# A change to a kernel

A Trainium2 kernel in Tile. Each change is traced through the code before it is run; then its result is given, and at the end why.

## The inputs

From the reference program:

~~~python
D_MODEL = 1024
BATCH = 1
SEQ = 512
DEPTH = 2
GRID_W = 64
CTX_LEN = 256
HEAD_DIM = 64
NA_HEADS = 6
NA_WIN_R = 8
NA_WIN_C = 16
SG_GROUPS = 4
SG_CHUNK = 128
GQA_Q_HEADS = 6
GQA_KV_HEADS = 2
Q_BLOCK = 128
ROPE_THETA = 10000.0
D_A = NA_HEADS * HEAD_DIM
D_B = SG_GROUPS * HEAD_DIM
D_C = GQA_Q_HEADS * HEAD_DIM
D_MIX = D_A + D_B + D_C
D_KV_C = GQA_KV_HEADS * HEAD_DIM
IN_SIZES = (D_A, D_A, D_A, 2 * D_B, D_C, D_KV_C, D_KV_C)
D_IN = 3 * D_A + 2 * D_B + D_C + 2 * D_KV_C
D_FF = int(math.ceil(8 * D_MODEL / 3 / 256)) * 256
N_MOD = 6
ALPHA = (2 * DEPTH) ** 0.25
BETA = (8 * DEPTH) ** -0.25
LN_EPS = 1e-6
kernel_name = "hybrid_na_sgmlp_gqa_deepnorm_prefix"
_drawn_inputs = setup_inputs
def setup_inputs(seed: int = 0) -> dict:
    key = jax.random.key(seed)
    ks = jax.random.split(key, 24)
    n = jax.random.normal
    f = jnp.float32
    return {
        "x": n(ks[0], (BATCH, SEQ, D_MODEL), f),
        "c": n(ks[1], (BATCH, D_MODEL), f),
        "ctx": n(ks[2], (BATCH, CTX_LEN, D_MODEL), f),
        "c_ctx": n(ks[3], (D_MODEL,), f),
        "w_mod": n(ks[4], (DEPTH, D_MODEL, N_MOD * D_MODEL), f) * (0.5 * D_MODEL ** -0.5),
        "b_mod": n(ks[5], (DEPTH, N_MOD * D_MODEL), f) * 0.02,
        "w_in": n(ks[6], (DEPTH, D_MODEL, D_IN), f) * D_MODEL ** -0.5,
        "rpb": n(ks[7], (DEPTH, NA_HEADS, 2 * NA_WIN_R - 1, 2 * NA_WIN_C - 1), f) * 0.02,
        "w_s": n(ks[8], (DEPTH, SG_GROUPS, SG_CHUNK, SG_CHUNK), f) * SG_CHUNK ** -0.5,
        "b_s": n(ks[9], (DEPTH, SG_GROUPS, SG_CHUNK), f) * 0.02,
        "g_sgu": 1.0 + 0.02 * n(ks[10], (DEPTH, D_B), f),
        "g_q": 1.0 + 0.02 * n(ks[11], (DEPTH, HEAD_DIM), f),
        "g_k": 1.0 + 0.02 * n(ks[12], (DEPTH, HEAD_DIM), f),
        "g_out": 1.0 + 0.02 * n(ks[13], (DEPTH, D_MIX), f),
        "w_o": n(ks[14], (DEPTH, D_MIX, D_MODEL), f) * (D_MIX ** -0.5 * BETA),
        "ln1_g": 1.0 + 0.02 * n(ks[15], (DEPTH, D_MODEL), f),
        "ln1_b": 0.02 * n(ks[16], (DEPTH, D_MODEL), f),
        "w_ffn_in": n(ks[17], (DEPTH, D_MODEL, 2 * D_FF), f) * D_MODEL ** -0.5,
        "w_ffn_out": n(ks[18], (DEPTH, D_FF, D_MODEL), f) * (D_FF ** -0.5 * BETA),
        "ln2_g": 1.0 + 0.02 * n(ks[19], (DEPTH, D_MODEL), f),
        "ln2_b": 0.02 * n(ks[20], (DEPTH, D_MODEL), f),
    }
def setup_inputs(seed=0):
    import zlib
    import numpy as np
    out = dict(_drawn_inputs(seed))
    spreads = {}
    factors = {'b_mod': 3.26, 'rpb': 8.0, 'b_s': 8.0, 'g_sgu': 8.0, 'g_q': 8.0, 'g_k': 8.0, 'g_out': 8.0}
    for name, (base, spread) in spreads.items():
        noise = np.random.default_rng([zlib.crc32(name.encode()), seed]).standard_normal(out[name].shape)
        drawn = base * np.exp(spread * noise) if base else spread * noise
        out[name] = jnp.asarray(drawn.astype(out[name].dtype))
    for name, factor in factors.items():
        out[name] = (out[name] * factor).astype(out[name].dtype)
    return out
~~~

## The kernel

This version passes the check below. Parts that the changes do not touch are left out, as marked.

~~~python
import heapq
from contextlib import ExitStack
import numpy as np
import concourse.bass as bass
import concourse.tile as tile
from concourse import mybir
from concourse._compat import with_exitstack
from concourse.masks import make_identity
F32 = mybir.dt.float32
F32R = mybir.dt.float32r
AF = mybir.ActivationFunctionType
ALU = mybir.AluOpType
AX = mybir.AxisListType
PSUM = bass.MemoryType.PSUM
DRAM = bass.MemoryType.DRAM
P = 128
D = 1024
KC = D // P
SEQ = 512
CTX = 256
TOK = SEQ + CTX
NT = TOK // P
NL = SEQ // P
ROWS = 8
COLS = 64
HD = 64
NH = 6
DFF = 2816
NFF = DFF // P
DEPTH = 2
ALPHA = (2 * DEPTH) ** 0.25
EPS = 1e-6
BIG = 1e30
WIN = 256
SPAN = 48 * ROWS
DCP = 63
QA, KA, VA, ZU, ZV, QC, KCOL, VC = 0, 384, 768, 1152, 1408, 1664, 2048, 2176
def head_perm():
    d = np.arange(HD).reshape(2, 2, 16)
    return d.transpose(1, 0, 2).reshape(-1)
# ... lines 41 to 57 left out
N_IN_PIECES = 9
def rope_tables():
    t = np.arange(SEQ)
    f = np.float32
    inv = (1.0 / (f(10000.0) ** (np.arange(16, dtype=f) / f(16)))).astype(f)
    row = (t // COLS).astype(f)
    col = (t % COLS).astype(f)
    ang = np.stack([row[:, None] * inv, col[:, None] * inv], axis=1).astype(f)
    cos = np.cos(ang.astype(np.float64)).astype(f).reshape(SEQ, 32)
    sin = np.sin(ang.astype(np.float64)).astype(f).reshape(SEQ, 32)
    c2 = np.concatenate([cos, cos], axis=1).reshape(NL, P, HD).transpose(1, 0, 2)
    s2 = np.concatenate([sin, -sin], axis=1).reshape(NL, P, HD).transpose(1, 0, 2)
    return np.ascontiguousarray(c2), np.ascontiguousarray(s2)
def window_masks():
    m = np.zeros((3, P, WIN), np.float32)
    for v, (cq0, ck0) in enumerate(((48, 32), (16, 8), (0, 0))):
        cq = cq0 + np.arange(P) // ROWS
        ck = ck0 + np.arange(WIN) // ROWS
        cs = np.clip(cq - 8, 0, COLS - 16)
        ok = (ck[None, :] >= cs[:, None]) & (ck[None, :] < cs[:, None] + 16)
        m[v] = np.where(ok, 0.0, BIG)
    return np.ascontiguousarray(m.transpose(1, 0, 2))
def lay_out(i):
    a = {k: np.asarray(v) for k, v in i.items()}
    L = DEPTH
# ... lines 83 to 113 left out
def bcast_rows(ap, n):
    return bass.AP(tensor=ap.tensor, offset=ap.offset, ap=[[0, P], [1, n]])
class Sched:
    def __init__(self):
        self.t, self.heap, self.n, self.inside, self.polls = 0.0, [], 0, False, []
    def at(self, when, fn):
        heapq.heappush(self.heap, (when, self.n, fn))
        self.n += 1
    def spawn(self, gen, delay=0.0):
        def step():
            d = next(gen, None)
            if d is not None:
                self.at(self.t + d, step)
        self.at(self.t + delay, step)
    def flush(self):
        if self.inside:
            return
        self.inside = True
        for p in self.polls:
            p()
        while self.heap and self.heap[0][0] <= self.t:
            heapq.heappop(self.heap)[2]()
        self.inside = False
    def tick(self, d):
        self.t += d
        self.flush()
    def wait(self, ready):
        while not ready():
            assert self.heap
            self.t = max(self.t, self.heap[0][0])
            self.flush()
    def drain(self):
        self.wait(lambda: not self.heap)
@with_exitstack
def tile_backbone(ctx: ExitStack, tc: tile.TileContext, io, out):
    nc = tc.nc
    ctx.enter_context(tc.manual_schedule())
    sd = Sched()
    def pool(es, name, bufs=1, side=None, space=None):
        kw = dict(name=name, bufs=bufs)
        if side:
            kw["side"] = side
        if space is not None:
            kw["space"] = space
        if space != DRAM:
            kw["reuse_waits"] = "tile"
        return es.enter_context(tc.tile_pool(**kw))
    base = pool(ctx, "base")
    small = pool(ctx, "small", 6)
    dram = pool(ctx, "dram", 1, space=DRAM)
    rawp = pool(ctx, "rawp", 2)
    wap = pool(ctx, "wap", 1)
    ident = base.tile([P, P], F32, name="ident")
    make_identity(nc, ident)
    identr = base.tile([P, P], F32R, name="identr")
    nc.vector.tensor_copy(out=identr, in_=ident)
    mhalf = base.tile([P, 8], F32, name="mhalf")
    nc.gpsimd.memset(mhalf, -0.5)
    modT = [base.tile([P, 2, 4, KC], F32, name=f"modT{l}") for l in range(DEPTH)]
    gout = base.tile([P, DEPTH, KC], F32, name="gout")
    bs = base.tile([P, DEPTH, 4], F32, name="bs")
    cc = base.tile([P, 2, KC], F32, name="cc")
    cs = base.tile([P, KC, 32], F32, name="cs")
    wsT = base.tile([P, 4, P], F32, name="wsT")
    gsg = base.tile([P, 256], F32, name="gsg")
    SH1, SC1, SH2, SC2 = range(4)
    g_dram = dram.tile([DEPTH, 2, 2, D], F32, name="g_dram")
    e_dram = dram.tile([ROWS, DEPTH * NH, DCP, ROWS], F32, name="e_dram")
    t_dram = dram.tile([P, DEPTH * NH, SPAN], F32, name="t_dram")
    x_dram = dram.tile([SEQ, D], F32, name="x_dram")
    hp = pool(ctx, "hT")
    xh = hp.tile([P, KC, SEQ], F32R, name="xh")
    xl = hp.tile([P, KC, SEQ], F32R, name="xl")
    ch = hp.tile([P, KC, CTX], F32R, name="ch")
    cl_ = hp.tile([P, KC, CTX], F32R, name="cl")
    ps = {}
    def open_ps():
        ps["es"] = ExitStack()
        ps["acc"] = pool(ps["es"], "acc", 4, space=PSUM)
        ps["big"] = pool(ps["es"], "big", 2, space=PSUM)
    def acc(name, dt=F32):
        return ps["acc"].tile([P, 512], dt, tag="acc", name=name)
    def big(name, dt=F32):
        return ps["big"].tile([P, 1024], dt, tag="big", name=name)
    def copy_act(o, i, scale=1.0):
        nc.scalar.activation(out=o, in_=i, func=AF.Copy, scale=scale)
    def sub(e, o, a, b):
        e.tensor_tensor(out=o, in0=a, in1=b, op=ALU.subtract)
    class Stream:
        def __init__(self):
            self.items, self.raws, self.done, self.live = [], {}, {}, {}
            self.lp = self.cp = 0
            self.dma_t = 0.0
            self.wb = None
            self.free = {"a": 1, "b": 0}
            self.fast = False
            self.next_t = 0.0
            self.in_phase = True
            self.between = None
            self.mods = {}
            self.gate = {}
        def open_b(self):
            self.es = ExitStack()
            self.wb = pool(self.es, "wbp", 2)
            self.free["b"] = 2
        def close_b(self):
            assert "b" not in self.live.values()
            self.es.close()
            self.free["b"] = 0
        def load(self, ahead=2):
            while self.lp < len(self.items) and self.lp < self.cp + ahead:
                key, src = self.items[self.lp]
                raw = rawp.tile([P, 2048], F32, tag="raw", name="raw")
                dst = raw
                if key[0] == "out":
                    dst = raw.rearrange("p (i n) -> p i n", i=2)
                nc.sync.dma_start(out=dst, in_=src)
                self.dma_t = max(self.dma_t, sd.t + 2.0) + 2.8
                self.raws[key] = (raw, self.dma_t)
                self.lp += 1
        def poll(self, force=False):
            while self.cp < len(self.items):
                key, _ = self.items[self.cp]
                if key not in self.raws:
                    self.load()
                raw, ready = self.raws[key]
                if not force and (ready > sd.t or self.next_t > sd.t):
                    return
                if key[0] == "mod":
                    if key[1:3] not in self.mods:
                        assert not force, key
                        return
                    self.cp += 1
                    self.mods[key[1:3]](raw)
                    self.done[key] = True
                else:
                    b_ok = self.free["b"] and not (key[0] == "o" and self.in_phase)
                    slot = "a" if self.free["a"] else ("b" if b_ok else None)
                    if slot is None:
                        assert not force, key
                        return
                    self.cp += 1
                    self.split(key, raw, slot)
                del self.raws[key]
                self.load()
                if force:
                    return
        def split(self, key, raw, slot):
            self.free[slot] -= 1
            w = (wap if slot == "a" else self.wb).tile([P, 2, 2048], F32R, tag="w", name="w")
            for i in range(2):
                s = slice(1024 * i, 1024 * (i + 1))
                copy_act(w[:, 0, s], raw[:, s])
                e = nc.vector if self.fast or i == 0 else nc.gpsimd
                sub(e, w[:, 1, s], raw[:, s], w[:, 0, s].bitcast(F32))
                if self.between:
                    self.between(i)
# ... lines 271 to 273 left out
        def get(self, *key):
            while key not in self.done:
                self.poll(force=True)
            w = self.done[key]
            return w[:, 0, :], w[:, 1, :]
        def release(self, *key):
            self.free[self.live.pop(key)] += 1
            del self.done[key]
        def finish_mods(self):
            while self.cp < len(self.items) and self.items[self.cp][0][0] == "mod":
                self.poll(force=True)
    st = Stream()
    IN_ORDER = (2, 3, 1, 0, 6, 7, 8, 5, 4)
    def mod_items(l, grp):
        return [(("mod", l, grp, k), io["w_mod"][l, k * P:(k + 1) * P, grp * 2048:(grp + 1) * 2048]) for k in range(KC)]
# ... lines 289 to 313 left out
    def rstd_of(var, n, scale=1.0):
        y = small.tile([P, 4, 8], F32, tag="nw", name="nw")
# ... lines 316 to 330 left out
    def rstd_pool(var, n, scale=1.0):
        y = small.tile([P, 2, 8], F32, tag="pw", name="pw")
        v, r = y[:, 0, 0:n], y[:, 1, 0:n]
        nc.gpsimd.tensor_scalar(out=v, in0=var, scalar1=scale, scalar2=EPS, op0=ALU.mult, op1=ALU.add)
        nc.gpsimd.tensor_tensor(out=r, in0=v, in1=mhalf[:, 0:n], op=ALU.pow)
        return r
    def stats(src, mv, width=D):
        n = max(1, width // 512)
        w = width // n
        s6 = small.tile([P, 2, 6], F32, tag="st", name="st")
        for i in range(n):
            nc.vector.bn_stats(out=s6[:, i, :], in_=src[:, i * w:(i + 1) * w])
        nc.vector.bn_aggr(out=mv, in_=s6[:, 0:n, :].rearrange("p a b -> p (a b)"))
    def make_mod(l, grp, pl, finish, bank):
        state = {"k": 0}
        def step(raw):
            k = state["k"]
            if k == 0:
                state["ps"] = bank("mod_ps")
                state["bm"] = pl.tile([P, 512], F32, tag="bm", name="bm")
                nc.gpsimd.dma_start(out=state["bm"], in_=io["b_mod"][l, grp])
            mp = state["ps"]
            for j in range(4):
                nc.tensor.matmul(
                    mp[32 * j:32 * j + 32, :], lhsT=cs[:, k, :], rhs=raw[:, j * 512:(j + 1) * 512],
                    start=(k == 0), stop=(k == KC - 1),
                )
            sd.t += 0.92
            state["k"] += 1
            if k == KC - 1:
                rows = pl.tile([P, 512], F32, tag="rows", name="rows")
                nc.vector.tensor_tensor(out=rows, in0=mp, in1=state["bm"], op=ALU.add)
                sd.spawn(tail(rows), 0.8)
        def tail(rows):
            kinds = (((SH1, 0.0), (SC1, 1.0)), (0, (SH2, 0.0)), ((SC2, 1.0), 1))[grp]
            tp = acc("mod_tp")
            for i in range(4):
                nc.tensor.transpose(tp[:, i * P:(i + 1) * P], rows[:, i * P:(i + 1) * P], ident)
            yield 0.5
            tv = tp.rearrange("p (i j q) -> p j i q", i=4, j=4)
            for half, kd in enumerate(kinds):
                for s in range(2):
                    if isinstance(kd, tuple):
                        nc.vector.tensor_scalar(
                            out=modT[l][:, s, kd[0], :].rearrange("p (j i) -> p j i", j=2),
                            in0=tv[:, 2 * half:2 * half + 2, :, s], scalar1=kd[1], scalar2=None, op0=ALU.add,
                        )
                    else:
                        for jj in range(2):
                            r = 32 * (2 * half + jj) + s
                            nc.gpsimd.dma_start(out=g_dram[l, kd, s:s + 1, jj * 512:(jj + 1) * 512], in_=rows[r:r + 1, :])
            finish()
        return step
    def split_h(tmp, hi, lo, e_hi, e_lo):
        if e_hi is nc.scalar:
            copy_act(hi, tmp)
        else:
            e_hi.tensor_copy(out=hi, in_=tmp)
        sub(e_lo, lo, tmp, hi.bitcast(F32))
    def ht_tile(t, k):
        if t < NL:
            return xh[:, k, t * P:(t + 1) * P], xl[:, k, t * P:(t + 1) * P]
        t -= NL
        return ch[:, k, t * P:(t + 1) * P], cl_[:, k, t * P:(t + 1) * P]
    def mm3(o, lhs, rhs, ks, cost):
        n = len(ks)
        for i, k in enumerate(ks):
            lh, ll = lhs(k)
            rh, rl = rhs(k)
            nc.tensor.matmul(o, lhsT=lh, rhs=rh, start=(i == 0), stop=False)
            nc.tensor.matmul(o, lhsT=lh, rhs=rl, start=False, stop=False)
            nc.tensor.matmul(o, lhsT=ll, rhs=rh, start=False, stop=(i == n - 1))
            sd.tick(3 * cost)
    def to_ht(l, t0, ns, sh, sc, pl):
        s = 1 if t0 >= NL else 0
        hh, hl = (ch, cl_) if s else (xh, xl)
        c0 = (t0 - NL if s else t0) * P
        for kk in range(KC // 2):
            tp = acc("tr_ps").rearrange("p (i j q) -> p i j q", i=2, j=2)
            tmp = pl.tile([P, 2, 2 * P], F32, tag="htmp", name="htmp")
# ... lines 411 to 415 left out
            for i in range(2):
                k = 2 * kk + i
                nc.scalar.activation(
                    out=tmp[:, i, :], in_=tp[:, i].rearrange("p a b -> p (a b)"), func=AF.Identity,
                    scale=modT[l][:, s, sc, k:k + 1], bias=modT[l][:, s, sh, k:k + 1],
                )
# ... lines 422 to 424 left out
    def norm_pair(xs, ns, rows, after):
        mv = small.tile([P, 2, 2], F32, tag="mv", name="mv")
# ... lines 427 to 449 left out
    def ln_rows(pl, src, tag, e=None):
        r = pl.tile([P, D], F32, tag=tag, name=tag)
        (e or nc.sync).dma_start(out=r, in_=bcast_rows(src, D))
        return r
# ... lines 454 to 457 left out
    lp = pool(late, "late0", 4)
# ... lines 459 to 461 left out
    nT = lp1.tile([P, KC, TOK], F32, name="nT")
    order0 = (4, 5, 0, 1, 2, 3)
    xs0 = {}
    for t in order0:
        xs0[t] = s1.tile([P, D], F32, tag=f"x{t}", name=f"x{t}")
        src = io["x"][t * P:(t + 1) * P, :] if t < NL else io["ctx"][(t - NL) * P:(t - NL + 1) * P, :]
# ... lines 468 to 471 left out
    def load_mod(k):
        raw = s1.tile([P, 2048], F32, tag=f"wm{k % 3}", name="wm")
        nc.sync.dma_start(out=raw, in_=io["w_mod"][0, k * P:(k + 1) * P, 0:2048])
        wm.append(raw)
# ... lines 476 to 480 left out
    def mod_step(k):
        step(wm[k])
        if k + 3 < KC:
            load_mod(k + 3)
    for j in range(0, NT, 2):
        pair = order0[j:j + 2]
        mv = small.tile([P, 2, 2], F32, tag="mv", name="mv")
# ... lines 488 to 503 left out
    sd.t = 34.0
    st.load()
    sd.t = 37.0
# ... lines 507 to 513 left out
    def modulate(s, c0, hh, hl, ks=range(KC)):
        d0 = 0 if s else c0
        for k in ks:
            tmp = lp.tile([P, 2 * P], F32, tag="htmp", name="htmp")
            src, scale, bias = nT[:, k, c0:c0 + CTX], modT[0][:, s, SC1, k:k + 1], modT[0][:, s, SH1, k:k + 1]
            nc.vector.tensor_scalar(out=tmp, in0=src, scalar1=scale, scalar2=bias, op0=ALU.mult, op1=ALU.add)
            hi, lo = hh[:, k, d0:d0 + CTX], hl[:, k, d0:d0 + CTX]
            nc.scalar.activation(out=hi, in_=src, func=AF.Identity, scale=scale, bias=bias)
            sub(nc.gpsimd if k % 2 else nc.vector, lo, tmp, hi.bitcast(F32))
# ... lines 523 to 526 left out
    def modulate_rest():
        for c0, t0 in ((0, 0), (CTX, 2)):
            modulate(0, c0, xh, xl)
            ready[t0] = ready[t0 + 1] = True
            yield 3.5
    sd.spawn(modulate_rest(), 2.0)
    def bias_windows():
        rp = io["rpb"]
        for rq in range(ROWS):
            src = bass.AP(tensor=rp.tensor, offset=rp.offset + 7 - rq, ap=[[DCP * 15, DEPTH * NH], [15, DCP], [1, ROWS]])
            nc.gpsimd.dma_start(out=e_dram[rq], in_=src)
            yield 1.5
        src = e_dram.rearrange("q h d k -> q h (d k)")
        for cq in range(16):
            s0 = (15 - cq) * ROWS
            nc.gpsimd.dma_start(out=t_dram[cq * ROWS:(cq + 1) * ROWS], in_=src[:, :, s0:s0 + SPAN])
            yield 1.5
    for l in range(DEPTH):
        full = l == 0
        qtiles = [4, 5, 0, 1, 2, 3] if full else [0, 1, 2, 3]
        tiles = [4, 5, 0, 1, 2, 3]
        nq = len(qtiles)
# ... lines 549 to 551 left out
        u = onat.tile([P, NT, 256], F32, name="u")
        qT = onat.tile([P, 3, TOK], F32, name="qT")
        oa = qT.rearrange("p c (t d) -> p c t d", t=NT)
        zv = qT.rearrange("p c t -> p (c t)")[:, 0:NT * 256].rearrange("p (t d) -> p t d", t=NT)
        qk = onat.tile([P, NT, 512], F32, name="qk")
        nc.gpsimd.dma_start(out=wsT, in_=io["w_s"][l])
        nc.gpsimd.dma_start(out=gsg, in_=bcast_rows(io["g_sgu"][l], 256))
        def ws(pi):
            hi, lo = st.get("in", l, pi)
            hi = hi.rearrange("p (k n) -> p k n", k=KC)
            lo = lo.rearrange("p (k n) -> p k n", k=KC)
            return lambda k: (hi[:, k, :], lo[:, k, :])
        def natural(w, t):
            o = acc("nat_ps")[:, 0:256]
            mm3(o, lambda k: ht_tile(t, k), w, range(KC), 0.109)
            return o
        def ev_v(t, o):
            v = zv[:, t, :]
            nc.scalar.activation(out=v, in_=o, func=AF.Gelu_apprx_tanh)
            def rest():
                mv = small.tile([P, 2], F32, tag="mv0", name="mv0")
                stats(v, mv, 256)
                r = rstd_pool(mv[:, 1:2], 1)
                nc.vector.tensor_scalar(out=v, in0=v, scalar1=mv[:, 0:1], scalar2=r, op0=ALU.subtract, op1=ALU.mult)
                nc.gpsimd.tensor_tensor(out=v, in0=v, in1=gsg, op=ALU.mult)
                yield None
            sd.spawn(rest(), 0.5)
        vt_ = qtiles if full else tiles[2:]
        for j in range(0, len(vt_), 2):
            for pi in (2, 3):
                w = ws(pi)
                for t in vt_[j:j + 2]:
# ... lines 584 to 587 left out
                    else:
                        nc.scalar.activation(out=u[:, t, :], in_=o, func=AF.Gelu_apprx_tanh)
        st.release("in", l, 2)
        st.release("in", l, 3)
        st.fast = False
        sd.wait(lambda: len(ready) == NT)
        sd.drain()
        late.close()
# ... lines 596 to 598 left out
        kT = adat.tile([P, 3, TOK], F32, name="kT")
        va = adat.tile([P, 9, 384], F32, name="va")
        vc = adat.tile([P, NT, P], F32, name="vc")
        stp = pool(att, "stp", 2, side="right")
        stk = {}
        def stack_a(hd):
            pr, o = hd // 2, (hd % 2) * HD
            a, b = slice(o, o + HD), slice(HD - o, P - o)
            n = nq * P
            q = stp.tile([P, TOK], F32R, tag="Q", name="Q")
            kh = stp.tile([P, TOK], F32R, tag="Kh", name="Kh")
            kl = stp.tile([P, TOK], F32R, tag="Kl", name="Kl")
            qs, ks = qT[a, pr, 0:n], kT[a, pr, :]
            stk["a", hd] = (q, kh, kl)
            copy_act(kh[a], ks)
            nc.gpsimd.tensor_copy(out=q[a, 0:n], in_=qs)
            sub(nc.vector, kl[a], ks, kh[a].bitcast(F32))
            nc.gpsimd.tensor_copy(out=kh[b], in_=kh[a].bitcast(F32))
            sub(nc.vector, q[b, 0:n], qs, q[a, 0:n].bitcast(F32))
            sub(nc.gpsimd, kl[b], ks, kh[a].bitcast(F32))
        with ExitStack() as es:
            sp = pool(es, "spi", 1, side="right")
            gq = sp.tile([P, 2, HD], F32, name="gq")
            nc.gpsimd.dma_start(out=gq[:, 0, :], in_=bcast_rows(io["g_q"][l], HD))
            nc.gpsimd.dma_start(out=gq[:, 1, :], in_=bcast_rows(io["g_k"][l], HD))
            rc = sp.tile([P, 2, NL, HD], F32, name="rc")
            rsn = sp.tile([P, 2, NL, HD], F32, name="rsn")
# ... lines 626 to 633 left out
            def mixing():
                for g in range(4):
                    o = acc("mix_ps")[:, 0:384].rearrange("p (t d) -> p t d", t=NT)[:, 0:nq, :]
                    nc.tensor.matmul(o, lhsT=wsT[:, g, :], rhs=zv[:, 0:nq, g * HD:(g + 1) * HD], start=True, stop=True)
                    sd.t += 0.65
                    ug = u[:, 0:nq, g * HD:(g + 1) * HD]
                    nc.vector.scalar_tensor_tensor(out=ug, in0=o, scalar=bs[:, l, g:g + 1], in1=ug, op0=ALU.add, op1=ALU.mult)
                    yield 1.0
            def rope(t, c0, n, which):
                q = qk[:, t, c0:c0 + n * HD].rearrange("p (h d) -> p h d", h=n)
                if t >= NL:
                    nc.gpsimd.tensor_tensor(out=q, in0=q, in1=gq[:, which:which + 1, :].to_broadcast([P, n, HD]), op=ALU.mult)
                    return
                m1 = sp.tile([P, 4, HD], F32, tag="m1", name="m1")[:, 0:n, :]
                m2 = sp.tile([P, 4, HD], F32, tag="m2", name="m2")[:, 0:n, :]
                nc.vector.tensor_tensor(out=m1, in0=q, in1=rc[:, which, t:t + 1, :].to_broadcast([P, n, HD]), op=ALU.mult)
                nc.vector.tensor_tensor(out=m2, in0=q, in1=rsn[:, which, t:t + 1, :].to_broadcast([P, n, HD]), op=ALU.mult)
                nc.vector.tensor_tensor(out=q[:, :, 0:32], in0=m1[:, :, 0:32], in1=m2[:, :, 32:64], op=ALU.add)
                nc.vector.tensor_tensor(out=q[:, :, 32:64], in0=m1[:, :, 32:64], in1=m2[:, :, 0:32], op=ALU.add)
            def ev_c(t, o, c0):
                sq = sp.tile([P, 256], F32, tag="sq", name="sq")
                nc.scalar.activation(out=sq, in_=o, func=AF.Square)
                ss = small.tile([P, 8], F32, tag="ss", name="ss")
                nc.vector.tensor_reduce(out=ss[:, 0:4], in_=sq.rearrange("p (h d) -> p h d", h=4), axis=AX.X, op=ALU.add)
                r = rstd_pool(ss[:, 0:4], 4, 1.0 / HD)
                def rest():
                    nc.vector.tensor_tensor(
                        out=qk[:, t, c0:c0 + 256].rearrange("p (h d) -> p h d", h=4), in0=o.rearrange("p (h d) -> p h d", h=4),
                        in1=r.rearrange("p (h o) -> p h o", o=1).to_broadcast([P, 4, HD]), op=ALU.mult,
                    )
                    if c0 == 0:
                        rope(t, 0, 4, 0)
                    else:
                        rope(t, 384, 2, 1)
                        if t in qtiles:
                            rope(t, 256, 2, 0)
# ... lines 670 to 696 left out
            def col_major(dst, px, scale=1.0):
                nc.scalar.activation(
                    out=dst[:, 0:SEQ].rearrange("p (c r) -> p r c", r=ROWS),
                    in_=px.rearrange("p (r c) -> p r c", r=ROWS), func=AF.Copy, scale=scale,
                )
            def ev_qk(dst, pr, scale):
                def f(px, pc):
                    col_major(dst[:, pr, :], px, scale)
                    if pc is not None:
                        nc.vector.tensor_scalar(out=dst[:, pr, SEQ:TOK], in0=pc, scalar1=scale, scalar2=None, op0=ALU.mult)
                return f
            def v_tiles(vt, starts, dst):
                for b in range(len(starts) // 3):
                    tp = acc("vt_ps").rearrange("p (i q) -> p i q", i=4)
                    for i in range(3):
                        s = starts[3 * b + i]
                        nc.tensor.transpose(tp[:, i, :], vt[:, s:s + P], ident)
                    sd.t += 0.33
                    nc.vector.tensor_copy(out=dst[:, 3 * b:3 * b + 3, :], in_=tp[:, 0:3, :])
                    yield 0.5
            def ev_va(pr):
                def f(px, pc):
                    vt = sp.tile([P, TOK], F32, tag="vt", name="vt")
                    col_major(vt, px)
                    nc.vector.tensor_copy(out=vt[:, SEQ:TOK], in_=pc)
                    sd.spawn(v_tiles(vt, [0, 128, 256, 384, 64, 192, 320, 512, 640], va[:, :, pr * P:(pr + 1) * P]), 0.9)
                return f
            def ev_vc(px, pc):
                vt = sp.tile([P, TOK], F32, tag="vt", name="vt")
                copy_act(vt[:, 0:SEQ], px)
                nc.vector.tensor_copy(out=vt[:, SEQ:TOK], in_=pc)
                sd.spawn(v_tiles(vt, [i * P for i in range(NT)], vc), 0.9)
            if full:
                sd.spawn(bias_windows())
            transposed(6, (ev_qk(kT, 0, 1.0), ev_qk(kT, 1, 1.0)), (True, True))
            transposed(7, (ev_qk(kT, 2, 1.0), ev_qk(qT, 2, -0.125)), (True, full))
            transposed(8, (ev_qk(qT, 0, -0.125), ev_qk(qT, 1, -0.125)), (full, full))
            sd.at(sd.t + 1.0, lambda: stack_a(0))
            sd.at(sd.t + 8.0, lambda: stack_a(1))
            transposed(5, (ev_va(0), ev_va(1)), (True, True))
            transposed(4, (ev_va(2), ev_vc), (True, True))
            sd.drain()
        st.close_b()
        ps.pop("es").close()
        wes = ExitStack()
        w1 = pool(wes, "wk1", 1)
        w2 = pool(wes, "wk2", 2)
        w3 = pool(wes, "wk3", 3)
        w4 = pool(wes, "wk4", 4)
# ... lines 746 to 749 left out
        def open_ring(width, n):
            if "es" in ring:
                ring["es"].close()
            ring["es"] = ExitStack()
            rp = pool(ring["es"], "ring", 1, space=PSUM)
            ring["free"] = [rp.tile([P, width], F32, name=f"ring{i}") for i in range(n)]
        def take():
            return ring["free"].pop(0)
        def give(r):
            ring["free"].append(r)
# ... lines 760 to 764 left out
        for grp in ((1, 2), (1,))[l]:
            mods_a.append(grp)
            st.mods[l, grp] = make_mod(l, grp, tp1, mods_a.pop, lambda name: macc.tile([P, 512], F32, tag="mod", name=name))
        tbz = tp1.tile([P, 7, WIN], F32, name="tbz")
        nc.gpsimd.memset(tbz[:, 6, :], 0.0)
        def merge_scale(src, width, ts_, pl):
            n = len(ts_)
            ss = small.tile([P, 8], F32, tag="ss", name="ss")
            for i, t in enumerate(ts_):
                sq = pl.tile([P, 384], F32, tag="sq", name="sq")
                so = sq[:, 0:width].rearrange("p (c d) -> p c d", d=P)
                nc.scalar.activation(out=so, in_=src[:, :, t, :], func=AF.Square, accum_out=ss[:, i:i + 1])
            r = rstd_pool(ss[:, 0:n], n, 1.0 / width)
            for i, t in enumerate(ts_):
                o = src[:, :, t, :]
                nc.gpsimd.tensor_scalar(out=o, in0=o, scalar1=r[:, i:i + 1], scalar2=None, op0=ALU.mult)
        def merge_chunk(src, c, k, perm, t0, n):
            hh, hl = (ch, cl_) if t0 >= NL else (xh, xl)
            d0 = (t0 - NL if t0 >= NL else t0) * P
            tp = acc("mg_ps")
            for i in range(n):
                nc.tensor.transpose(tp[:, i * P:(i + 1) * P], src[:, c, t0 + i, :], ident)
            sd.t += n * 0.11
            tmp = w2.tile([P, 512], F32, tag="mtmp", name="mtmp")
            if perm and t0 == 0:
                o_ap = tmp.rearrange("p (r c) -> p c r", r=ROWS)
                i_ap = tp.rearrange("p (c r) -> p c r", r=ROWS)
            else:
                o_ap, i_ap = tmp[:, 0:n * P], tp[:, 0:n * P]
            copy_act(o_ap, i_ap, gout[:, l, k:k + 1])
            split_h(tmp[:, 0:n * P], hh[:, k, d0:d0 + n * P], hl[:, k, d0:d0 + n * P], nc.vector, nc.gpsimd)
        def merge_tile(src, ncn, k0, t, pl, tag):
            hh, hl = (ch, cl_) if t >= NL else (xh, xl)
            d0 = (t - NL if t >= NL else t) * P
            tp = acc("mt_ps").rearrange("p (c q) -> p c q", c=4)
            tmp = pl.tile([P, 4, P], F32, tag=tag, name="mtmp")
            for c in range(ncn):
                nc.tensor.transpose(tp[:, c, :], src[:, c, t, :], ident)
            sd.t += 0.33
            for c in range(ncn):
                copy_act(tmp[:, c, :], tp[:, c, :], gout[:, l, k0 + c:k0 + c + 1])
            split_h(tmp[:, 0:ncn, :], hh[:, k0:k0 + ncn, d0:d0 + P], hl[:, k0:k0 + ncn, d0:d0 + P], nc.vector, nc.gpsimd)
        runs = ((0, NL), (NL, 2)) if full else ((0, NL),)
        ob = u.rearrange("p t (c d) -> p c t d", d=P)
        oc = qk[:, :, 0:384].rearrange("p t (c d) -> p c t d", d=P)
        def table_a(hd):
            traw = tp1.tile([P, SPAN], F32, tag="traw", name="traw")
            nc.sync.dma_start(out=traw, in_=t_dram[:, l * NH + hd, :])
            tb = tbz[:, 3 * (hd % 2):3 * (hd % 2) + 3, :]
            nc.sync.dma_start(out=tb, in_=io["mask"])
            stk["traw", hd] = traw
        def table_b(hd):
            traw = stk["traw", hd]
            tb = tbz[:, 3 * (hd % 2):3 * (hd % 2) + 3, :]
            win = bass.AP(tensor=traw.tensor, offset=traw.offset, ap=[list(traw.ap[0]), [64, 3], [1, WIN]])
            sub(nc.gpsimd, tb, tb, win)
        def split_c(key, c0, ts_):
            n = len(ts_)
            w = w2.tile([P, NT, P], F32R, tag="qn", name="qn")
            src = qk[:, 0:n, c0:c0 + HD]
            nc.gpsimd.tensor_copy(out=w[:, 0:n, 0:HD], in_=src)
            sub(nc.gpsimd, w[:, 0:n, HD:P], src, w[:, 0:n, 0:HD].bitcast(F32))
            stk[("s",) + key] = w
        def half(w, n, d):
            h = n // 2
            r = acc("half_ps")
            for i in range(h):
                nc.tensor.transpose(r.bitcast(F32R)[:, i * P:(i + 1) * P], w[:, d * h + i, :], identr)
            sd.t += 0.056 * h
            return slice(d * h * P, (d + 1) * h * P), r[:, 0:h * P]
        def stack_k(kv, d):
            if d == 0:
                stk["k", kv] = tuple(stp.tile([P, TOK], F32R, tag=f"K{c}", name=f"K{c}") for c in "hl")
            kh, kl = stk["k", kv]
            s, r = half(stk["s", "k", kv], NT, d)
            for e, o0 in ((copy_act, 0), (nc.vector.tensor_copy, HD)):
                e(kh[o0:o0 + HD, s], r[0:HD])
                e(kl[o0:o0 + HD, s], r[HD:P])
        def stack_c(hd, d):
            if d == 0:
                stk["c", hd] = (stp if hd in (0, 1, 3, 4) else stk["pc"]).tile([P, TOK], F32R, tag="Q", name="Q")
            s, r = half(stk["s", "q", hd], nq, d)
            (copy_act if d else nc.vector.tensor_copy)(stk["c", hd][:, s], r)
        class Unit:
            def col(self, j):
                return j * P if self.nch <= 4 else (j // 3) * 512 + (j % 3) * P
        units = []
        order = [("a", hd, t) for hd in range(NH) for t in qtiles]
        order += [("c", hd, t) for hd in range(3) for t in qtiles] + [("c", hd, t) for t in qtiles for hd in range(3, 6)]
        for kind, hd, t in order:
            un = Unit()
            un.kind, un.hd, un.t, un.i = kind, hd, t, len(units)
            units.append(un)
        def emit_scores(un):
            t, hd = un.t, un.hd
            mn = small.tile([P, 1], F32, tag="mn", name="mn")
            pt = w4.tile([P, TOK], F32, tag="p", name="p")
            if un.i % 2 == 0:
                un.sm = small.tile([P, 2], F32, tag="sm", name="sm")
# ... lines 864 to 886 left out
            S = take()
# ... lines 888 to 907 left out
        def emit_exp(un):
            nc.scalar.activation(out=un.pt[:, 0:un.nk], in_=un.src, func=AF.Exp, scale=-1.0, bias=un.mn, accum_out=un.ss)
        def emit_trans(un):
            pT = w3.tile([P, NT, P], F32, tag="pT", name="pT")
            for j in range(un.nch):
                c = un.col(j)
                nc.tensor.transpose(un.S[:, c:c + P], un.pt[:, j * P:(j + 1) * P], ident)
            un.pT = pT
        def emit_copy(un):
            pT = un.pT.rearrange("p a b -> p (a b)")
            if un.nch <= 4:
                copy_act(pT[:, 0:un.nch * P], un.S[:, 0:un.nch * P])
            else:
                h = un.nch // 2 * P
                copy_act(pT[:, 0:h], un.S[:, 0:h])
                nc.vector.tensor_copy(out=pT[:, h:2 * h], in_=un.S[:, 512:512 + h])
            give(un.S)
        def emit_pv(m):
            pair = units[2 * m:2 * m + 2]
            o = pvp.tile([P, 512], F32, tag="pv", name="o_ps")
            n = pair[0].nch
            for i in range(n):
                for d, un in enumerate(pair):
                    nc.tensor.matmul(o[d * HD:(d + 1) * HD, 0:P], lhsT=un.vs[i], rhs=un.pT[:, i, :], start=(i == 0), stop=(i == n - 1))
            pair[0].o = o
        def evac_pv(m):
            un = units[2 * m]
            un.oT = w2.tile([P, P], F32, tag="oT", name="oT")
            nc.vector.tensor_copy(out=un.oT, in_=un.o[:, 0:P])
            un.rs = small.tile([P, 2], F32, tag="rsm", name="rsm")
            nc.vector.reciprocal(out=un.rs, in_=un.sm)
        def emit_back(m):
            un = units[2 * m]
            nc.tensor.transpose(un.o[:, P:2 * P], un.oT, ident)
        def emit_norm(m):
            u0, u1 = units[2 * m:2 * m + 2]
            for d, un in enumerate((u0, u1)):
                nc.vector.tensor_scalar(out=un.dst, in0=u0.o[:, P + d * HD:P + (d + 1) * HD], scalar1=u0.rs[:, d:d + 1], scalar2=None, op0=ALU.mult)
        nu = len(units)
        jobs = {}
        def at(i, f, *args):
            jobs.setdefault(i, []).append((f, args))
        def close_tabs():
            tes.close()
            stk["pces"] = ExitStack()
            stk["pc"] = pool(stk["pces"], "pcq", 2)
        first_c = NH * nq
        at(-1, table_a, 0)
        at(-1, table_b, 0)
        at(-1, table_a, 1)
        at(0, table_b, 1)
        for hd in range(2, NH):
            b0 = hd * nq
            if hd % 2 == 0:
                at(b0 - 5, stack_a, hd)
            else:
                at(b0 - nq - 2, stack_a, hd)
            at(b0 - nq - 2, table_a, hd)
            at(b0 - 4, table_b, hd)
        for j, (c, (t0, n)) in enumerate([(c, r) for c in range(2) for r in runs]):
            at(5 + 2 * j, merge_chunk, ob, c, 3 + c, False, t0, n)
        at(2, merge_scale, ob, 256, list(range(nq)), w1)
        f = first_c
        kcol = lambda kv: 384 + kv * HD
        at(f - nq - 5, split_c, ("k", 0), kcol(0), tiles)
        at(f - nq - 4, split_c, ("q", 0), 0, qtiles)
        at(f - 4, split_c, ("q", 1), HD, qtiles)
        at(f - 2, close_tabs)
        at(f - 2, split_c, ("k", 1), kcol(1), tiles)
        for d in range(2):
            at(f - nq - 3 + d, stack_k, 0, d)
            at(f - nq - 1 + d, stack_c, 0, d)
            at(f + d, stack_c, 1, d)
            at(f + 2 + d, stack_k, 1, d)
        for hd, b0, b1 in ((2, nq - 4, nq - 1), (3, nq + 1, nq + 3), (4, 2 * nq - 4, 2 * nq - 1), (5, 2 * nq - 2, 2 * nq + 1)):
            at(f + b0, split_c, ("q", hd), hd * HD, qtiles)
            for d in range(2):
                at(f + b1 + d, stack_c, hd, d)
        for j, (t0, n) in enumerate(runs):
            at(f + 2 + j, merge_scale, oa, 384, list(range(t0, t0 + n)), w1)
        for j, (c, (t0, n)) in enumerate([(c, r) for c in range(3) for r in runs]):
            at(f + 7 + j, merge_chunk, oa, c, c, True, t0, n)
        c3 = f + 3 * nq
        last = []
        for j, t in enumerate(qtiles):
            e = c3 + 3 * j + 5
            if e + 2 < nu + 2:
                at(e, merge_scale, oc, 384, [t], w1)
                at(e + 2, merge_tile, oc, 3, 5, t, w2, "mtmp")
            else:
                last.append(t)
        def run_jobs(i):
            for f_, args in jobs.pop(i, []):
                f_(*args)
        run_jobs(-1)
        nxt, td = [0], [0]
        def trans_upto(n):
            news = units[td[0]:n]
            for un in news:
                emit_trans(un)
            td[0] = max(td[0], n)
            return news
        def scores_upto(i):
            news = []
            while nxt[0] < nu and nxt[0] <= i + (2 if units[nxt[0]].kind == "c" else 3):
                if nxt[0] == first_c:
                    for un in trans_upto(first_c):
                        emit_copy(un)
                    open_ring(1024, 3)
                emit_scores(units[nxt[0]])
                news.append(units[nxt[0]])
                nxt[0] += 1
            return news
        def rest(news):
            for un in news:
                emit_min(un)
                emit_exp(un)
        rest(scores_upto(-1))
        for i in range(nu + 2):
            pv = i // 2 - 1 if i % 2 == 0 else -1
            back = (i - 3) // 2 if i % 2 else -1
            fresh = trans_upto(min(i + 1, nu))
            if i + 2 == first_c:
                st.finish_mods()
# ... lines 1032 to 1046 left out
            if back >= 0:
                emit_norm(back)
            run_jobs(i)
            sd.tick(2.1 if units[min(i, nu - 1)].kind == "c" else 1.5)
        assert not jobs, sorted(jobs)
        stk["pces"].close()
        ring["es"].close()
        pes.close()
# ... lines 1055 to 1057 left out
        st.open_b()
        st.in_phase = False
        xes = ExitStack()
        xp = pool(xes, "xp")
        x = xp.tile([P, NT, D], F32, name="x")
        late = ExitStack()
        lp = pool(late, "late", 2)
        lp3 = pool(late, "late3", 3)
        lp1 = pool(late, "late1", 1)
        streams = (0, 1) if full else (0,)
        G = [ln_rows(lp1, g_dram[l, 0, s], f"g{s}", nc.gpsimd) for s in streams]
        for t in qtiles:
            if full:
                src = io["x"][t * P:(t + 1) * P, :] if t < NL else io["ctx"][(t - NL) * P:(t - NL + 1) * P, :]
            else:
                src = x_dram[t * P:(t + 1) * P, :]
            nc.gpsimd.dma_start(out=x[:, t, :], in_=src)
        rows = [ln_rows(lp1, io["lnp"][l, i], f"l{i}", nc.gpsimd) for i in range(2)]
        mdone = set(qtiles) - set(last)
        def tail_merge():
            for t in last:
                merge_scale(oc, 384, [t], lp)
                yield 3.0
                merge_tile(oc, 3, 5, t, lp, "htmp")
                yield 2.0
                mdone.add(t)
        st.fast = True
        sd.spawn(tail_merge())
        def residual(t, o, c0, n):
            tmp = lp.tile([P, 512], F32, tag="htmp", name="wtmp")[:, 0:n]
            xs_ = x[:, t, c0:c0 + n]
            nc.vector.tensor_tensor(out=tmp, in0=o, in1=G[1 if t >= NL else 0][:, c0:c0 + n], op=ALU.mult)
            nc.vector.scalar_tensor_tensor(out=xs_, in0=xs_, scalar=ALPHA, in1=tmp, op0=ALU.mult, op1=ALU.add)
        def ow(pi):
            hi, lo = st.get("o", l, pi)
            hi = hi.rearrange("p (k n) -> p k n", k=KC)
            lo = lo.rearrange("p (k n) -> p k n", k=KC)
            return lambda k: (hi[:, k, :], lo[:, k, :])
        for pi in range(2):
            w = ow(pi)
            for t in qtiles:
                sd.wait(lambda: t in mdone)
                o = acc("wo_ps")[:, 0:256]
# ... lines 1101 to 1103 left out
        w2_, w3_ = ow(2), ow(3)
        st.fast = False
        ready2 = {}
        def chain(t0, rows, l_, sh, sc, flags, aff=True):
            ns = [lp3.tile([P, D], F32, tag="n", name="n") for _ in range(2)]
            def after():
                yield from to_ht(l_, t0, ns, sh, sc, lp)
                flags[t0] = flags[t0 + 1] = True
            return norm_pair([x[:, t0 + i, :] for i in range(2)], ns, rows, after)
        for j, t in enumerate(qtiles):
            o = acc("wo_ps")
            mm3(o[:, 0:256], lambda k: ht_tile(t, k), w2_, range(KC), 0.109)
# ... lines 1116 to 1123 left out
        def ffn_in(g):
# ... lines 1125 to 1136 left out
            for pi, (hh, hl, c0, n, g0, tt) in enumerate(parts):
                if g == 0:
                    sd.wait(lambda: tt in ready2)
                for i, (hi, lo) in enumerate(wv_):
# ... lines 1141 to 1145 left out
                    if gg is None:
# ... lines 1147 to 1151 left out
                        gg = (gp.tile([P, 2, TOK], F32R, tag="gh", name="gh"), gp.tile([P, 2, TOK], F32R, tag="gl", name="gl"))
                    if pi == len(parts) - 1:
                        st.release("fin", l, 2 * g + i)
                    sg = lp.tile([P, 512], F32, tag="htmp", name="sg")[:, 0:n]
# ... lines 1156 to 1159 left out
        def ffn_out(gs, gts, fin=None):
# ... lines 1161 to 1165 left out
            for t in (range(nq) if fin else qtiles):
# ... lines 1167 to 1174 left out
                tmp = lp3.tile([P, D], F32, tag="n", name="ytmp")
# ... lines 1176 to 1185 left out
                def store():
                    for i in range(2):
                        tt = t - 1 + i
                        nc.sync.dma_start(out=out[tt * P:(tt + 1) * P, :], in_=x[:, tt, :])
                    yield None
# ... lines 1191 to 1193 left out
            def spill():
                for i in range(2):
                    tt = t - 1 + i
                    nc.gpsimd.dma_start(out=x_dram[tt * P:(tt + 1) * P, :], in_=x[:, tt, :])
                yield None
# ... lines 1199 to 1201 left out
        NG = NFF // 2
        prev = None
        mods_left = []
        for g in range(NG):
            cur = ffn_in(g)
            if g == 0:
                sd.wait(lambda: len(ready2) == nq)
                for t in qtiles:
                    copy_act(x[:, t, :], x[:, t, :], ALPHA)
                G = [ln_rows(lp1, g_dram[l, 1, s], f"g{s}", nc.gpsimd) for s in streams]
# ... lines 1212 to 1231 left out
_INS = ["x", "ctx", "cc", "w_mod", "b_mod", "w_in", "w_o", "w_ffn_in", "w_ffn_out", "rpb", "w_s", "b_s", "g_sgu", "g_q", "g_k",
        "g_out", "lnp", "cos", "sin", "mask"]
def build(nc, arrays):
    io = {k: nc.dram_tensor(f"in_{k}_dram", arrays[k].shape, F32, kind="ExternalInput").ap() for k in _INS}
    out = nc.dram_tensor("out_dram", (SEQ, D), F32, kind="ExternalOutput").ap()
    with tile.TileContext(nc) as tc:
        tile_backbone(tc, io, out)
def kernel(**inputs):
    import concourse.bacc as bacc
    from concourse.bass_utils import run_bass_kernel_spmd
    arrays = lay_out(inputs)
    nc = bacc.Bacc("TRN2", target_bir_lowering=False, num_devices=1)
    build(nc, arrays)
    r = run_bass_kernel_spmd(nc, [{f"in_{k}_dram": arrays[k] for k in _INS}], core_ids=[0])
    return r.results[0]["out_dram"].reshape(1, SEQ, D)
~~~

## The check

Each version is built for the chip and then run in the instruction-level simulator with its race detector on. The run must end, and the outputs must be finite and agree with the reference within bounds. A version can fail by a data race, a semaphore race, a deadlock, NaN or inf, wrong values, a read of memory that it has not written, or a refusal by the build. The simulator fills memory that was never written with NaN and refuses most reads of bytes that still belong to an earlier tile. Tile gives a tile its slot at its first write; tiles of one tag take their slots in the order in which the code first writes them, while other ready work may be reordered; a deadlock over slots is found when the kernel is built.

## Change 1, to the kernel above

~~~diff
--- before.py
+++ after.py
@@ -228,7 +228,7 @@
                 if key[0] == "out":
                     dst = raw.rearrange("p (i n) -> p i n", i=2)
                 nc.sync.dma_start(out=dst, in_=src)
-                self.dma_t = max(self.dma_t, sd.t + 2.0) + 2.8
+                self.dma_t = max(self.dma_t, sd.t + 2.2) + 2.95
                 self.raws[key] = (raw, self.dma_t)
                 self.lp += 1
         def poll(self, force=False):
@@ -366,7 +366,6 @@
             tp = acc("mod_tp")
             for i in range(4):
                 nc.tensor.transpose(tp[:, i * P:(i + 1) * P], rows[:, i * P:(i + 1) * P], ident)
-            yield 0.5
             tv = tp.rearrange("p (i j q) -> p j i q", i=4, j=4)
             for half, kd in enumerate(kinds):
                 for s in range(2):
@@ -380,6 +379,7 @@
                             r = 32 * (2 * half + jj) + s
                             nc.gpsimd.dma_start(out=g_dram[l, kd, s:s + 1, jj * 512:(jj + 1) * 512], in_=rows[r:r + 1, :])
             finish()
+            yield 0.0
         return step
     def split_h(tmp, hi, lo, e_hi, e_lo):
         if e_hi is nc.scalar:
@@ -611,9 +611,9 @@
             qs, ks = qT[a, pr, 0:n], kT[a, pr, :]
             stk["a", hd] = (q, kh, kl)
             copy_act(kh[a], ks)
-            nc.gpsimd.tensor_copy(out=q[a, 0:n], in_=qs)
-            sub(nc.vector, kl[a], ks, kh[a].bitcast(F32))
-            nc.gpsimd.tensor_copy(out=kh[b], in_=kh[a].bitcast(F32))
+            nc.vector.tensor_copy(out=q[a, 0:n], in_=qs)
+            sub(nc.gpsimd, kl[a], ks, kh[a].bitcast(F32))
+            nc.vector.tensor_copy(out=kh[b], in_=ks)
             sub(nc.vector, q[b, 0:n], qs, q[a, 0:n].bitcast(F32))
             sub(nc.gpsimd, kl[b], ks, kh[a].bitcast(F32))
         with ExitStack() as es:
@@ -767,17 +767,15 @@
             st.mods[l, grp] = make_mod(l, grp, tp1, mods_a.pop, lambda name: macc.tile([P, 512], F32, tag="mod", name=name))
         tbz = tp1.tile([P, 7, WIN], F32, name="tbz")
         nc.gpsimd.memset(tbz[:, 6, :], 0.0)
-        def merge_scale(src, width, ts_, pl):
-            n = len(ts_)
-            ss = small.tile([P, 8], F32, tag="ss", name="ss")
-            for i, t in enumerate(ts_):
-                sq = pl.tile([P, 384], F32, tag="sq", name="sq")
-                so = sq[:, 0:width].rearrange("p (c d) -> p c d", d=P)
-                nc.scalar.activation(out=so, in_=src[:, :, t, :], func=AF.Square, accum_out=ss[:, i:i + 1])
-            r = rstd_pool(ss[:, 0:n], n, 1.0 / width)
-            for i, t in enumerate(ts_):
-                o = src[:, :, t, :]
-                nc.gpsimd.tensor_scalar(out=o, in0=o, scalar1=r[:, i:i + 1], scalar2=None, op0=ALU.mult)
+        def merge_sq(src, width, t, pl):
+            ss = small.tile([P, 1], F32, tag="ss", name="ss")
+            sq = pl.tile([P, 384], F32, tag="sq", name="sq")
+            so = sq[:, 0:width].rearrange("p (c d) -> p c d", d=P)
+            nc.scalar.activation(out=so, in_=src[:, :, t, :], func=AF.Square, accum_out=ss)
+            stk["r", width, t] = rstd_pool(ss, 1, 1.0 / width)
+        def merge_scale(src, width, t):
+            o = src[:, :, t, :]
+            nc.vector.tensor_scalar(out=o, in0=o, scalar1=stk["r", width, t], scalar2=None, op0=ALU.mult)
         def merge_chunk(src, c, k, perm, t0, n):
             hh, hl = (ch, cl_) if t0 >= NL else (xh, xl)
             d0 = (t0 - NL if t0 >= NL else t0) * P
@@ -822,7 +820,7 @@
             n = len(ts_)
             w = w2.tile([P, NT, P], F32R, tag="qn", name="qn")
             src = qk[:, 0:n, c0:c0 + HD]
-            nc.gpsimd.tensor_copy(out=w[:, 0:n, 0:HD], in_=src)
+            nc.vector.tensor_copy(out=w[:, 0:n, 0:HD], in_=src)
             sub(nc.gpsimd, w[:, 0:n, HD:P], src, w[:, 0:n, 0:HD].bitcast(F32))
             stk[("s",) + key] = w
         def half(w, n, d):
@@ -965,8 +963,10 @@
             at(b0 - nq - 2, table_a, hd)
             at(b0 - 4, table_b, hd)
         for j, (c, (t0, n)) in enumerate([(c, r) for c in range(2) for r in runs]):
-            at(5 + 2 * j, merge_chunk, ob, c, 3 + c, False, t0, n)
-        at(2, merge_scale, ob, 256, list(range(nq)), w1)
+            at(nq + 4 + 2 * j, merge_chunk, ob, c, 3 + c, False, t0, n)
+        for j in range(nq):
+            at(j, merge_sq, ob, 256, j, w1)
+            at(j + 3, merge_scale, ob, 256, j)
         f = first_c
         kcol = lambda kv: 384 + kv * HD
         at(f - nq - 5, split_c, ("k", 0), kcol(0), tiles)
@@ -983,17 +983,19 @@
             at(f + b0, split_c, ("q", hd), hd * HD, qtiles)
             for d in range(2):
                 at(f + b1 + d, stack_c, hd, d)
-        for j, (t0, n) in enumerate(runs):
-            at(f + 2 + j, merge_scale, oa, 384, list(range(t0, t0 + n)), w1)
+        for j, t in enumerate(qtiles):
+            at(f - nq + j + 4, merge_sq, oa, 384, t, w1)
+            at(f - nq + j + 7, merge_scale, oa, 384, t)
         for j, (c, (t0, n)) in enumerate([(c, r) for c in range(3) for r in runs]):
-            at(f + 7 + j, merge_chunk, oa, c, c, True, t0, n)
+            at(f + 8 + j, merge_chunk, oa, c, c, True, t0, n)
         c3 = f + 3 * nq
         last = []
         for j, t in enumerate(qtiles):
             e = c3 + 3 * j + 5
-            if e + 2 < nu + 2:
-                at(e, merge_scale, oc, 384, [t], w1)
-                at(e + 2, merge_tile, oc, 3, 5, t, w2, "mtmp")
+            if e + 3 < nu + 2:
+                at(e, merge_sq, oc, 384, t, w1)
+                at(e + 2, merge_scale, oc, 384, t)
+                at(e + 3, merge_tile, oc, 3, 5, t, w2, "mtmp")
             else:
                 last.append(t)
         def run_jobs(i):
@@ -1047,7 +1049,7 @@
             if back >= 0:
                 emit_norm(back)
             run_jobs(i)
-            sd.tick(2.1 if units[min(i, nu - 1)].kind == "c" else 1.5)
+            sd.tick(2.3 if units[min(i, nu - 1)].kind == "c" else 1.6)
         assert not jobs, sorted(jobs)
         stk["pces"].close()
         ring["es"].close()
@@ -1076,8 +1078,10 @@
         mdone = set(qtiles) - set(last)
         def tail_merge():
             for t in last:
-                merge_scale(oc, 384, [t], lp)
-                yield 3.0
+                merge_sq(oc, 384, t, lp)
+                yield 1.5
+                merge_scale(oc, 384, t)
+                yield 0.5
                 merge_tile(oc, 3, 5, t, lp, "htmp")
                 yield 2.0
                 mdone.add(t)
~~~

### Trace

**Step 1. The hunks.**
1. `load`: `dma_t` constants only.
2. `tail`: `yield 0.5` is removed after the `mod_tp` transposes.
3. `tail`: `yield 0.0` is added after `finish()`.
4. `stack_a`: the `q[a]` and `kh[b]` copies move to VectorE, `kl[a]` moves to GpSimd, and `kh[b]` now reads `ks`.
5. `merge_scale` is split into `merge_sq` (tags `ss`, `sq`, `pw`, key `stk["r", width, t]`) and a VectorE `merge_scale`.
6. `split_c`: the high copy moves to VectorE.
7. `ob` jobs become per tile, and the chunks move to `nq + 4 + 2 * j`.
8. `oa` and `oc` jobs get new indices.
9. Tick constants only.
10. `tail_merge` uses the new pair.

**Step 2. Hunks 1, 2, 3 and 9.** These constants move the point at which code is traced. `tail` still contains a yield, so it is a generator. Its first `next` runs the transposes, the `modT` writes and `finish()` in one go. The reads of `tp` follow the writes in program order and Tile tracks them. `mod_tp` is held for a shorter span than before.

**Step 3. Hunk 4, operands.** Take hd = 0, so a = 0:64 and b = 64:128.
- `nc.vector.tensor_copy(out=kh[b], in_=ks)` has one input on partitions 0-63 and its output on 64-127. The existing line `e(kh[o0:o0 + HD, s], r[0:HD])` already shifts a VectorE copy by 64 partitions.
- `sub(nc.gpsimd, kl[a], ks, kh[a]...)` has both inputs starting on partition `o`. It reads `kh[a]`, written by ScalarE.
- `sub(nc.vector, q[b], qs, q[a])` also has both inputs on `a`. The Trainium skill, "VectorE: DVE Perf Modes", ties its hang to two SBUF inputs starting in different quadrants, which is not the case here. The same page warns that a same-engine read after a write needs a semaphore. `q[a]` is such a pair, and Tile records that dependency.

Is the value of `kh[b]` still right? It is now VectorE's F32R rounding of `ks`, while `kl` is `ks` minus ScalarE's rounding. The Trainium skill does not say whether the two roundings agree. A disagreement would be at most one F32R rounding step. The risk is small and stays open.

**Step 4. Hunk 6.** VectorE writes `w[:, 0:n, 0:HD]` from SBUF, and GpSimd subtracts it from `src` afterwards. The low part is formed from the high part actually stored, so the sum is exact.

**Step 5. `ob` jobs.** With nq = 6, squares run at 0..5, scales at 3..8, and chunks at 10, 12, 14, 16. With nq = 4, squares run at 0..3, scales at 3..6, and chunks at 8, 10. Every chunk follows every scale. The tiles `range(nq)` are those of the old call. `accum_out=ss` is [P, 1], and `r` is an SBUF [P, 1] scalar, legal on VectorE.

Tag `pw` has 6 slots. An `r` lives 3 trips, and at most 3 are live at once: at trip 3, `merge_scale` of tile 0 is traced before `merge_sq` of tile 3, by order of `at`. That fits in 6.

**Step 6. When a unit is normalised.** For odd i, `back = (i - 3) // 2`, and `emit_norm(back)` comes before `run_jobs(i)`. Pair m, units 2m and 2m+1, is written to `un.dst` at i = 2m + 3. So an even unit u is written at u + 3 and an odd unit at u + 2. The assignment of `un.dst` is in the left-out part of `emit_scores`. The old jobs are consistent with the "a" units writing `oa`: the last pair is written at f + 1, and the old `merge_scale` of `oa` began at f + 2.

**Step 7. `oa` jobs.** Head 5 of tile `qtiles[j]` is unit f - nq + j, and f - nq is even. It is written at f - nq + j + 3 (j even) or + 2 (j odd). `merge_sq` runs at f - nq + j + 4, which is later.
- Layer 0, f = 36: j = 0 is unit 30, written at 33, squared at 34, scaled at 37. j = 5 is unit 35, written at 37, squared at 39, scaled at 42. Chunks run at 44..49.
- Layer 1, f = 24: squares run at 24..27, scales at 27..30, chunks at 32..34.

`oa` aliases `qT`. Could a square or scale come before the last read of `qT`? `stack_a(5)` runs at b0 - nq - 2, which is 22 in layer 0 and 14 in layer 1, well before these jobs.

`w1` is used for `sq` as before. These `r` tiles do not overlap the `ob` ones in time.

**Step 8. `oc` jobs.** Tile j has units c3 + 3j .. c3 + 3j + 2, with c3 = 54 and nu = 72 in layer 0. The last unit is written at c3 + 3j + 5 for j even, the same trip as `e` but before `run_jobs`, and at c3 + 3j + 4 for j odd. The index `e` is unchanged.

The test `e + 3 < 74` gives, for e = 59, 62, 65, 68, the values 62, 65, 68, 71, all in range. For e = 71 it gives 74, which fails. So `last` now holds j = 4 and 5, tiles 2 and 3. Under the old test, 73 < 74 kept j = 4 in the loop.

In layer 1, c3 = 36 and nu = 48: e = 41, 44 give 44, 47 < 50, and e = 47 gives 50, which fails. `last` is again tiles 2 and 3.

The highest job index is 71 and 47, within `range(nu + 2)`, so `assert not jobs` holds.

**Step 9. Key collision.** `oa` and `oc` share the keys `("r", 384, t)`. The last `oa` read is at 42 (layer 0) or 30 (layer 1), and the first `oc` write is at 59 or 41. In layer 1 each key is rewritten by `merge_sq` before `merge_scale` reads it, so no stale tile from layer 0 is used.

**Step 10. `tail_merge` with two tiles.** `mdone` excludes tiles 2 and 3. The first `ow` loop runs `sd.wait(lambda: t in mdone)` before each tile's matmuls, and the spawned generator keeps the heap filled until both are added. `merge_tile` writes columns `t * P` of `xh` and `xl` at k = 5..7, and these are disjoint from the tiles being read.

`lp` has 2 slots per tag. Each `sq` is only written. Each `htmp` from `merge_tile` is written and consumed within one call, as is `wtmp` in `residual`. `mt_ps` is likewise consumed within its call. No slot is held across a yield except `r`, for 1.5 time units. `qk` belongs to `onat`, whose closing lines are left out. The old tail already read `oc` at this point.

**Step 11. Tag `ss`.** It is consumed at once by `rstd_pool`. Tag sizes do not grow, since `ev_c` keeps the [P, 8] tile.

**Step 12. Weighing.** No certain fault appears in the printed lines. The riskiest new access is `merge_sq` on `oa` at `f - nq + j + 4`. It is closed by `emit_norm(back)` with `back = (i - 3) // 2`, which writes the last head at least one trip earlier. The remaining possibilities are, in order, a slot cycle caused by the shifted trace timing in left-out code, and the rounding match of step 3. The version is expected to pass.

Verdict before the run: it passes the check (chance of passing: 82 in 100).

### Result

The version deadlocked.

~~~text
DeadlockException: Deadlock detected!
Tile raw_12422 (needed by I-12423, InstDMACopy from kernel.py::230) is waiting for a slot of tag 'raw' (without tag= or offset=, a tile's tag is its name) of pool 'rawp' (bufs=2); all of that tag's slots are held by raw_11175, raw_11248.
Tile qn_11816 (needed by I-11817, InstTensorCopy from kernel.py::823) is waiting for a slot of tag 'qn' (without tag= or offset=, a tile's tag is its name) of pool 'wk2' (bufs=2); all of that tag's slots are held by qn_11753, qn_11777.
Tile half_ps_11846 (needed by I-11847, InstMatmult from kernel.py::830) is waiting for a slot of tag 'acc' of pool 'aux' (bufs=1); all of that tag's slots are held by half_ps_11841.
If the tiles on a line above must be live at the same time, raise bufs= for their tag or give some of them another tag.
  line 1248, in kernel: build(nc, arrays)
  line 1241, in build: with tile.TileContext(nc) as tc:
~~~

## Trying a fix

Layer 1, nq = 4: `split_c` takes `qn` for heads 4, 3 and 5 at f + 4, f + 5 and f + 6. Heads 4 and 3 hold both slots (qn_11753, qn_11777) until their second `stack_c` at f + 8, so qn_11816 waits. Its copy now heads VectorE's queue, moved there by hunk 6. At f + 7 `stack_c` of head 3 fills half_ps_11841, whose VectorE copy stands behind it; head 4's half_ps_11846 needs that only `acc` slot, so PE never reaches f + 8. The raw line likely follows from this. Head 2 makes the same slip: split at f, while heads 1 and kv 1 hold both slots until f + 1. A repair must trace a split after the releasing transposes. Moving the two indices keeps the VectorE copy.

~~~diff
--- before.py
+++ after.py
@@ -980,5 +980,5 @@
             at(f + d, stack_c, 1, d)
             at(f + 2 + d, stack_k, 1, d)
-        for hd, b0, b1 in ((2, nq - 4, nq - 1), (3, nq + 1, nq + 3), (4, 2 * nq - 4, 2 * nq - 1), (5, 2 * nq - 2, 2 * nq + 1)):
+        for hd, b0, b1 in ((2, nq - 3, nq - 1), (3, nq + 1, nq + 3), (4, 2 * nq - 4, 2 * nq - 1), (5, 2 * nq, 2 * nq + 1)):
             at(f + b0, split_c, ("q", hd), hd * HD, qtiles)
             for d in range(2):
~~~

Head 5 now splits at f + 8 and head 2 at f + 1 in layer 1, each registered after the `stack_c` that frees its slot; layer 0 gives f + 12 and f + 3. No `qn` copy then waits for later code. Both splits still precede their own `stack_c`, and no slot or space is added. Head 5's `qk` columns are read before any `oc` merge. A hidden second fault, in left-out code or in the F32R rounding of `kh[b]`, is the remaining risk. Chance of passing: 86 in 100.

The patched version passed the check.

The run confirms that the patched version builds and passes the simulator; it was not run on a chip. The patch cures the fault: a `qn` tile is now requested only after the printed code has freed a slot. It gives up lead: head 5 is split one trip before its first `stack_c` instead of three, in layer 0 as well, where the old index left no third live tile, and head 2 two trips before instead of three. Head 2's shift was not tested alone, and the message does not call for it: in layer 1 the tiles it shows as holders, those of heads 4 and 3, were first written after head 2's. "A repair must trace a split after the releasing transposes" was too strict: the kernel before the change keeps the early splits with the copy on GpSimd and passes.

## Why change 1 failed

Under `tc.manual_schedule()`, which this kernel enters for all engines, a slot wait holds up everything behind it on its engine. The Trainium skill, "PSUM — Partial Sum Buffer", states that the VectorE and GpSimd queues are strict FIFO. Where `tc.manual_schedule()` fixes the engine's order, a pooled tile's first write may wait only for work that needs nothing later from that same engine.

The early splits also stand in the passing kernel. There the waiting copy sat on GpSimd, while `stack_c` runs on TensorE, VectorE and ScalarE, so the slots could still be freed.

On a chip. The build stops while the instructions are being ordered, so no program exists and nothing reaches a chip.

The trace in hindsight. Step 4 checked only values for the `split_c` hunk: "The low part is formed from the high part actually stored, so the sum is exact." It assumed that moving the first write of `w` to VectorE could not block anything. It never counted live `qn` tiles against `pool(wes, "wk2", 2)`.

Putting nq = 4 into the tuple of split indices gives a third live tile twice, at f + 0 and at f + 6. The two differ in what stands before the transposes that free a slot. At f + 0 these are in the d = 1 call of `stack_c` for head 1, and the VectorE copy of its d = 0 call, which frees their `acc` slot, is traced before the split; the message shows later splits already holding their slots. At f + 6 the freeing transposes come after the d = 0 calls of f + 7, whose copies the last line of `stack_c` puts on VectorE, behind the waiting split.

Step 12 placed a slot cycle "in left-out code"; the overlap is in printed lines. The rounding doubt of step 3 remains in the patched version, and the simulator pass does not settle it for the chip.

To carry over. When the first write of a pooled tile moves to another engine, count the live tiles of its tag at every job index, for each layer's sizes. Where that write must wait for a slot, check whether the work that frees the slot depends on a later instruction of the new engine.
